# A change to a kernel

A Trainium2 kernel in raw Bass. Each change is traced through the code before it is run; then its result is given, and at the end why.

## The inputs

From the reference program:

~~~python
D_MODEL = 1024
BATCH = 1
SEQ = 256
DEPTH = 1
D_MIX = D_MODEL
D_CONV = D_MIX // 2
CONV_GROUPS = 8
D_GLA = D_MIX - D_CONV
GLA_HEADS = 4
HEAD_V = D_GLA // GLA_HEADS
HEAD_K = HEAD_V // 2
D_GLA_K = GLA_HEADS * HEAD_K
GATE_RANK = 16
GATE_NORMALIZER = 16.0
CHUNK = 64
D_FF = 2816
CONV_WIDTH = 3
EPS = 1e-6
SPLIT_SIZES = (D_CONV, D_CONV, D_CONV,
               D_GLA_K, D_GLA_K, D_GLA, D_GLA,
               GATE_RANK, GATE_RANK)
D_IN = sum(SPLIT_SIZES)
DEPTH_2 = 2
HEAD_DIM = 64
N_HEADS_TOTAL = D_MODEL // HEAD_DIM
N_HEADS_FOX = N_HEADS_TOTAL // 2
N_HEADS_SB = N_HEADS_TOTAL - N_HEADS_FOX
N_HEADS_SWA = N_HEADS_TOTAL
N_KV_SWA = max(1, N_HEADS_SWA // 8)
WINDOW = 128
Q_BLOCK = 128
ROPE_THETA = 500000.0
ROPE_DIM = HEAD_DIM // 4
D_FF_2 = ((8 * D_MODEL // 3 + 127) // 128) * 128
N_EXPERTS = 8
TOP_K = 2
D_FF_EXPERT = 7 * D_MODEL // 2
D_PLE = 256
LN_EPS = 1e-5
N_EVEN = (DEPTH_2 + 1) // 2
N_ODD = DEPTH_2 // 2
DEEPNORM_ALPHA = (2.0 * DEPTH_2) ** 0.25
def setup_inputs(seed=0):
    out = dict(first_inputs(seed))
    for name, value in second_inputs(seed + 1).items():
        if name != "x":
            out[name + "_2"] = value
    return out
def setup_inputs(seed=0):
    import zlib
    import numpy as np
    out = dict(_drawn_inputs(seed))
    spreads = {}
    factors = {'gate_bias_fwd': 3.655, 'gate_bias_bwd': 3.135, 'c_sinks_2': 7.821, 'router_b_2': 6.476}
    for name, (base, spread) in spreads.items():
        noise = np.random.default_rng([zlib.crc32(name.encode()), seed]).standard_normal(out[name].shape)
        drawn = base * np.exp(spread * noise) if base else spread * noise
        out[name] = jnp.asarray(drawn.astype(out[name].dtype))
    for name, factor in factors.items():
        out[name] = (out[name] * factor).astype(out[name].dtype)
    return out
~~~

## The kernel

This version passes the check below. Parts that the changes do not touch are left out, as marked.

~~~python
from contextlib import ExitStack
import concourse.bass as bass
from concourse import mybir
ALU = mybir.AluOpType
ACT = mybir.ActivationFunctionType
F32 = mybir.dt.float32
F32R = mybir.dt.float32r
I32 = mybir.dt.int32
U32 = mybir.dt.uint32
AX_X = mybir.AxisListType.X
P = 128
SEQ, D = 256, 1024
NT = SEQ // P
KD = D // P
NB = 512
RING = 4
# ... lines 17 to 36 left out
N_EXP, D_EXP, D_PLE = 8, 3584, 256
KE = D_EXP // P
ITEMS = N_EXP + 3
ALPHA = 4.0 ** 0.25
SB_SETS = 3
SCW = 3 * P
NEG = -1.0e30
DECAY = 1.0 / 16.0
N_STREAM = ["w_in", "w_out", "w_up", "w_down", "ab_in", "ab_out", "ffn_up", "ffn_down", "ple0", "qkv", "c_out",
            "moe", "ple1"]
def weight_plan(w):
    def wide(m, k, n0, n):
        step = min(k, CHUNK // n) if n < NB else CHUNK // NB
        return (n0, n, [(k0, min(step, k - k0), m) for k0 in range(0, k, step)])
    def project(m, k, n):
        return [wide(m, k, n0, min(NB, n - n0)) for n0 in range(0, n, NB)]
    def gated(m):
        out = []
        for n0 in range(0, D_FF, NB):
            n = min(NB, D_FF - n0)
# ... lines 57 to 66 stand in the diff
        ("ab_in", project(w["ab_in"], KD, AB_IN)), ("ab_out", project(w["ab_out"], KD, D)),
        ("ffn_up", gated(w["ffn_up"])), ("ffn_down", project(w["ffn_down"], KF, D)),
        ("ple0", ple(0)),
        ("qkv", project(w["qkv"], KD, SWA_IN)), ("c_out", project(w["c_out"], KD, D)),
        ("moe", []), ("ple1", ple(1)),
    ]
MOE_PAIRS = D_EXP // NB
# ... lines 74 to 76 left out
def build(nc, a, out, upto="end"):
    weights = dict(
        w_in=a["w_in"][0], w_out=a["w_out"][0], w_up=a["w_up"][0], w_down=a["w_down"][0],
        ab_in=a["ab_w_in_2"][0], ab_out=a["ab_w_out_2"][0], ffn_up=a["ffn_w_gate_up_2"][0],
        ffn_down=a["ffn_w_down_2"][0], qkv=a["c_w_qkv_2"][0], c_out=a["c_w_out_2"][0],
        ple_gate=[a["ple_w_gate_2"][0], a["ple_w_gate_2"][1]],
        ple_proj=[a["ple_w_proj_2"][0], a["ple_w_proj_2"][1]],
# ... lines 84 to 87 left out
    live = set(N_STREAM[:stop])
    phase, chunk0 = {}, {}
    c = b = 0
    for name, blocks in plan:
        phase[name], chunk0[name] = [], c
        for n0, n, pieces in blocks:
            phase[name].append((b, c, n0, n, pieces))
            b, c = b + 1, c + len(pieces)
    N_STATIC = c
    width = {cc + i: n * nk for bl in phase.values() for _, cc, _, n, ps in bl for i, (_, nk, _) in enumerate(ps)}
    LOOPS = {"w_in": (3, 2 * NB), "ab_in": (3, 2 * NB), "w_up": (5, NB), "ffn_up": (5, NB)}
    with ExitStack() as ctx:
        free = [-(-nc.sbuf_base // 64) * 64]
        TOP = 229344
        def nbytes(shape):
            n = 4
            for s in shape[1:]:
                n *= s
            return -(-n // 32) * 32
# ... lines 107 to 113 left out
        def layout(first, *specs):
            made = []
            for name, shape, dt in specs:
                made.append(at(name, shape, dt, first))
                first += nbytes(shape)
            return made
        sems = {}
        def S(name):
            if name not in sems:
                sems[name] = ctx.enter_context(nc.semaphore(name))
            return sems[name]
# ... lines 125 to 141 left out
        stat = sb("stat", [P, 16])
        bn = sb("bn", [P, NT, 2, 6])
# ... lines 144 to 147 left out
        at_phase = at_xt + 2 * nbytes([P, KD, SEQ])
        xt_hi, xt_lo = layout(at_xt, ("xt_hi", [P, KD, SEQ], F32R), ("xt_lo", [P, KD, SEQ], F32R))
        (junk,) = layout(at_xt, ("junk", [P, NT, D], F32))
        (p0, logd, tmp0, cum, e1, e2, e3, qk0, conv_w, gate_w, dec, ss8) = layout(
            at_phase, ("p0", [P, NT, D_IN], F32), ("logd", [P, NT, NB], F32), ("tmp0", [P, NT, NB], F32),
# ... lines 153 to 155 left out
        o_logd = at_phase + nbytes([P, NT, D_IN])
        (kout, st, lrt) = layout(
            o_logd, ("kout", [P, NT, NB], F32),
            ("st", [P, 2, 2, 2 * NT, P], F32),
            ("lrt", [2 * RANK + 1, SEQ], F32))
        (state, q_half) = layout(
            at_xt, ("state", [P, 4, 4, HEAD_V], F32), ("q_half", [P, 2, 4, SEQ], F32))
        (ht_hi, ht_lo, ug, uv, cw, cw_rows) = layout(
            at_phase, ("ht_hi", [P, KF, SEQ], F32R), ("ht_lo", [P, KF, SEQ], F32R), ("ug", [P, 4, SEQ], F32),
            ("uv", [P, 4, SEQ], F32), ("cw", [P, 3, 2 * KF], F32), ("cw_rows", [2 * KF, 3, P], F32))
        (p1, qk1, pt, stick, mask_fox, neg_head, ct, fbias, lf, cq, smx, mask_sb, keep_sb) = layout(
            at_phase, ("p1", [P, NT, AB_IN], F32), ("qk1", [P, 8, SEQ], F32), ("pt", [P, 2, SCW], F32),
# ... lines 168 to 170 left out
            ("keep_sb", [P, SCW], F32))
        (s_all,) = layout(at_xt, ("s_all", [P, N_AB, SCW], F32))
        (p2, qk2, pt2, mask_swa, kdup, rope, rtmp, smx2, sink, s_more) = layout(
            at_phase, ("p2", [P, NT, SWA_IN], F32), ("qk2", [P, 10, SEQ], F32), ("pt2", [P, 2, SCW], F32),
# ... lines 175 to 183 stand in the diff
            ("mg", [P, NB], F32), ("mh", [P, 2, NB], F32), ("rw", [P, KD, N_EXP], F32))
        (ys_hi, ys_lo, sel, selt, gslot) = layout(
            at_xt, ("ys_hi", [P, D], F32R), ("ys_lo", [P, D], F32R), ("sel", [P, NT, P], F32R),
            ("selt", [P, SEQ], F32R), ("gslot", [P, 1], F32))
        psum = ctx.enter_context(nc.psum_tensor("psum", [P, 8, NB], F32))
        acc = [[psum[:, 2 * s + t, :] for t in range(NT)] for s in range(2)]
        scr = psum[:, 4:8, :]
# ... lines 191 to 200 left out
        R_ITEM = MOE_CHUNKS // RING
        def item_width(k):
            down = MOE_UP_CHUNKS <= k < MOE_CHUNKS
            return NB * MOE_DOWN[(k - MOE_UP_CHUNKS) % len(MOE_DOWN)] if down else CHUNK
# ... lines 205 to 207 left out
        def split_loop(eng, name, body, me=None, unroll=False):
            bl = phase[name]
            if name in LOOPS and not unroll:
                trips, _ = LOOPS[name]
# ... lines 212 to 225 left out
        def wait_used(eng, c, r=0):
            eng.wait_ge(S("w_used"), RING + c + RING * r)
        def wait_evacuated(eng, bb, r=0):
            eng.wait_ge(S(f"acc_free{bb % 2}"), bb // 2 + 2 + r)
        def last_block(name):
            return phase[name][-1][0]
        def wait_phase_evacuated(eng, name):
            wait_evacuated(eng, last_block(name))
            wait_evacuated(eng, last_block(name) - 1)
        def end_chunk(name):
            _, cc, _, _, ps = phase[name][-1]
            return cc + len(ps)
        @block.sync
        def _(sp):
            for t in range(NT):
                sp.dma_start(x[:, t, :], a["x"][0, t * P:(t + 1) * P, :]).then_inc(S(f"x_landed{t}"), 16)
            def load(k, r, src, nk, n):
                sp.wait_ge(S("lo_ready"), k + 1 + RING * r)
                sp.dma_start(w_raw[:, k % RING, 0:nk * n].rearrange("p (k n) -> p k n", n=n), src)\
                  .then_inc(S(f"w_landed{k % RING}"), 16)
            def loads(name, r0=0):
                def body(blocks, r):
                    for _, cc, n0, n, ps in blocks:
                        for i, (k0, nk, m) in enumerate(ps):
                            load(cc + i, r + r0, m[k0 * P:(k0 + nk) * P, sl(ncol(name, n0, r), n)]
                                 .rearrange("(k p) n -> p k n", p=P), nk, n)
                split_loop(sp, name, body)
            for name in N_STREAM[:min(stop, 11)]:
                loads(name)
            if "moe" in live:
                def expert(e, r):
                    k = N_BEFORE_MOE
                    for j in range(MOE_PAIRS):
                        for n0 in (j * NB, D_EXP + j * NB):
                            for k0 in (0, 4):
                                load(k, r, moe_up[bass.ds(e, 1), k0 * P:(k0 + 4) * P, n0:n0 + NB]
                                     .rearrange("e (k p) n -> p (e k) n", p=P), 4, NB)
                                k += 1
                    for n0 in (0, NB):
                        k0 = 0
                        for nk in MOE_DOWN:
                            load(k, r, moe_down[bass.ds(e, 1), k0 * P:(k0 + nk) * P, n0:n0 + NB]
                                 .rearrange("e (k p) n -> p (e k) n", p=P), nk, NB)
                            k, k0 = k + 1, k0 + nk
                with sp.Fori(0, N_EXP) as i:
                    expert(i, i * R_ITEM)
                sp.wait_ge(S("routed"), 1)
                n_items = sp.value_load(route_i[0:1, 3:4], min_val=N_EXP, max_val=ITEMS)
                for j in range(ITEMS - N_EXP):
                    with sp.If(n_items > N_EXP + j):
                        e = sp.value_load(route_i[0:1, j:j + 1], min_val=0, max_val=N_EXP - 1)
                        expert(e, (N_EXP + j) * R_ITEM)
# ... lines 278 to 286 stand in the diff
            return scr[:, 2 * (c_ % 2) + i // 4, (i % 4) * P:(i % 4 + 1) * P]
        gains = [("norm_mix_pre", 0), ("norm_mix_post", 0), ("norm_ffn_pre", 0), ("norm_ffn_post", 0),
                 ("ln_mix_g_2", 0), ("ln_mix_b_2", 0), ("ln_ffn_g_2", 0), ("ln_ffn_b_2", 0),
                 ("ln_mix_g_2", 1), ("ln_mix_b_2", 1), ("ln_ffn_g_2", 1), ("ln_ffn_b_2", 1)]
        @block.gpsimd
        def _(pool):
            def one(ins):
                pool.drain()
            def gain_row(i):
# ... lines 296 to 298 left out
                pool.dma_start(gain[:, i % 2, :], a[g][l:l + 1, :].broadcast_to([P, D]))\
# ... lines 300 to 319 left out
            for src, r, cc in (("gate_up_fwd", 0, 0), ("gate_up_bwd", RANK, N_GK)):
                pool.dma_start(gate_w[r:r + RANK, cc:cc + N_GK], a[src][0]).then_inc(S("gate_w_landed"), 16)
            for src, cc in (("gate_bias_fwd", 0), ("gate_bias_bwd", N_GK)):
                pool.dma_start(gate_w[2 * RANK:2 * RANK + 1, cc:cc + N_GK], a[src]).then_inc(S("gate_w_landed"), 16)
# ... lines 324 to 331 left out
            for bb in (0, 1, 2):
                wait_evacuated(pool, bb)
# ... lines 334 to 336 left out
            one(pool.tensor_tensor(gc, gc, gv, ALU.mult))
            pool.memset(gv, 0.0)
            one(pool.memset(ya, 0.0))
            for dst, src in ((gv[1:P, :, :], gc[0:P - 1, :, :]), (gv[0:1, 1:2, :], gc[P - 1:P, 0:1, :]),
                             (ya[0:P - 1, :, :], gc[1:P, :, :]), (ya[P - 1:P, 0:1, :], gc[0:1, 1:2, :])):
                pool.dma_start(dst, src).then_inc(S("shift_landed"), 16)
            pool.wait_ge(S("shift_landed"), 64)
            for dst, tap in ((ya, 2), (gv, 0), (gc, 1)):
                for t in range(NT):
                    pool.tensor_tensor(dst[:, t, :], dst[:, t, :], conv_w[:, tap, :], ALU.mult)
            one(None)
            one(pool.tensor_tensor(gv, gv, gc, ALU.add))
            one(pool.tensor_tensor(ya, ya, gv, ALU.add))
            pool.tensor_tensor(ya, ya, p0[:, :, C_GB:C_GB + D_HALF], ALU.mult).then_inc(S("ya_ready"), 1)
# ... lines 351 to 356 stand in the diff
            if "ab_in" in live:
                for i in (4, 5):
                    gain_row(i)
                wait_phase_evacuated(pool, "w_down")
# ... lines 361 to 368 left out
                    keep(t[:, SEQ:SCW], [[1, P]], -1, -1, fill)
                keep(neg_head[:], [[1, N_AB], [0, P]], 0, -1, 0.0)
                keep(neg_head[:], [[-1, N_AB], [0, P]], 0, 1, 0.0)
                pool.drain().then_inc(S("ab_masks_ready"), 1)
# ... lines 373 to 382 stand in the diff
                pool.dma_start(rope[:], a["rope"].rearrange("c (t p) n -> p c t n", p=P)).then_inc(S("rope_landed"), 16)
                pool.dma_start(sink[:], a["c_sinks_2"].broadcast_to([P, N_SWA])).then_inc(S("sink_landed"), 16)
                one(pool.memset(mask_swa[:], 0.0))
                keep(mask_swa[:, 0:P], [[-1, P]], 0, 1, NEG)
                keep(mask_swa[:, P:SCW], [[-1, SEQ]], P, 1, NEG)
                keep(mask_swa[:, P:SCW], [[1, SEQ]], -1, -1, NEG)
                pool.drain().then_inc(S("swa_mask_ready"), 1)
            if "moe" in live:
                for i in (10, 11):
# ... lines 392 to 400 stand in the diff
            for s in range(2):
                act.sem_inc(S(f"acc_free{s}"), 1)
            def copy(o, i, func=ACT.Copy, **kw):
                return act.activation(o, i, func, **kw)
            def round_chunk(k, r, n):
                act.wait_ge(S(f"w_landed{k % RING}"), 16 * (k // RING + 1) + 16 * r)
                wait_used(act, k - RING + 1, r)
                copy(w_hi[:, k % RING, 0:n], w_raw[:, k % RING, 0:n]).then_inc(S("hi_ready"), 1)
            def round_to(c, r=0):
                while me.chunk < (c if me.looping else min(c, me.cap)):
                    round_chunk(me.chunk, r, CHUNK if me.looping else width[me.chunk])
                    me.chunk += 1
            def root(n):
                act.wait_ge(S("ms_ready"), n + 1)
                copy(stat[:, 2:4], stat[:, 0:2], ACT.Sqrt).then_inc(S("root_ready"), 1)
            def operand(m):
                for j in range(4):
                    act.wait_ge(S("t_ready"), 4 * m + j + 1)
                    copy(xt_hi[:, 4 * (j % 2):4 * (j % 2) + 4, (j // 2) * P:(j // 2 + 1) * P],
                         scr[:, j, :].rearrange("p (k n) -> p k n", n=P)).then_inc(S("xt_hi_ready"), 1)
            def evacuate(name, dst):
                def body(blocks, r):
                    for bb, cc, n0, n, ps in blocks:
                        round_to(cc + len(ps) + 2, r)
                        wait_used(act, cc + len(ps), r)
                        for t in range(NT):
                            i = copy(dst[:, t, sl(ncol(name, n0, r), n)], acc[bb % 2][t][:, 0:n])
                        i.then_inc(S(f"acc_free{bb % 2}"), 1)
# ... lines 429 to 435 left out
            def squares(name):
                for bb, cc, n0, n, ps in phase[name]:
                    round_to(cc + len(ps) + 2)
                    wait_used(act, cc + len(ps))
# ... lines 440 to 457 left out
            copy(lrt[0:2 * RANK, :], scr[0:2 * RANK, 0, 0:SEQ]).then_inc(S("lrt_ready"), 1)
            act.wait_ge(S("qk_t"), 1)
            copy(qk0[:, 0:2, :], scr[:, 1, :].rearrange("p (f n) -> p f n", n=SEQ), scale=HEAD_K ** -0.5)
            copy(qk0[:, 2:4, :], scr[:, 2, :].rearrange("p (f n) -> p f n", n=SEQ)).then_inc(S("qk0_ready"), 1)
# ... lines 462 to 474 left out
            for t in range(NT):
                act.wait_ge(S("kout_t"), t + 1)
                copy(kout[:, t, :], scr[:, 3 * t, :]).then_inc(S("kout_ready"), 1)
# ... lines 478 to 530 left out
            if "ab_in" in live:
# ... lines 532 to 535 left out
                for g in range(2):
                    for tile in range(4):
                        act.wait_ge(S("ab_t"), 4 * g + tile + 1)
                        copy(qk1[:, 2 * tile:2 * tile + 2, :], scr[:, tile, :].rearrange("p (f n) -> p f n", n=SEQ),
# ... lines 540 to 560 left out
            def up_gated(blocks, r):
                (bg, cg, n0, n, _), (bv, cv, _, _, _) = blocks
                j, nc_ = n0 // NB, n // P
                round_to(cv + 2)
                wait_used(act, cv)
                if j:
                    act.wait_ge(S("h_ready"), KP + j)
                copy(ug[:, 0:nc_, :], acc_tall(bg % 2, nc_), ACT.Silu).then_inc(S(f"acc_free{bg % 2}"), 1)
# ... lines 569 to 595 stand in the diff
                operand(7)
                evacuate("qkv", p2)
                for j in range(3):
                    act.wait_ge(S("swa_t"), j + 1)
                    nb = 4 if j < 2 else 2
                    if j < 2:
                        copy(qk2[:, 4 * j:4 * j + 4, :], scr[:, 2 * (j % 2):2 * (j % 2) + 2, :]
                             .rearrange("p b (f n) -> p (b f) n", n=SEQ), scale=DH ** -0.5)\
                            .then_inc(S("qk2_ready"), 1)
                    else:
                        copy(qk2[:, 8:10, :], scr[:, 0, :].rearrange("p (f n) -> p f n", n=SEQ))\
# ... lines 607 to 616 left out
            def take_item(n, k, r):
                act.wait_ge(S("gathered"), 3 * n + 1)
                copy(xg_hi[:], scr[:, 2:4, :].rearrange("p b (k n) -> p (b k) n", n=P)).then_inc(S("xg_hi_ready"), 1)
                rounds(k, k + 2, r)
                act.wait_ge(S("gathered"), 3 * n + 3)
                copy(selt[:], scr[:, 2, 0:SEQ])
                copy(gslot[:], scr[:, 2, SEQ:SEQ + 1]).then_inc(S("selt_ready"), 1)
            def item(i):
# ... lines 625 to 641 left out
                for n in range(2):
# ... lines 643 to 645 left out
                    wait_used(act, c0 + end, r)
                    copy(ys_hi[:, n * NB:(n + 1) * NB], psum[:, 4 + n, :], scale=gslot[:, 0:1])\
                        .then_inc(S("ys_hi_ready"), 1)
                take_item(i + 1, k, r)
# ... lines 650 to 655 stand in the diff
                n_items = act.value_load(route_i[0:1, 3:4], min_val=N_EXP, max_val=ITEMS)
                rounds(0, 2, 0)
                take_item(0, 2, 0)
                with act.Fori(0, ITEMS) as i:
                    with act.If(i < n_items):
# ... lines 661 to 664 left out
            if "ple1" in live:
                me.chunk += RING
                ple(1, 10, n_items * R_ITEM)
        @block.vector
        def _(dve):
            me = Place()
            dve.sem_inc(S("lo_ready"), RING)
            TT, STT, TS = dve.tensor_tensor, dve.scalar_tensor_tensor, dve.tensor_scalar
            used_rows = [0]
            def split_chunk(k, r, n):
                dve.wait_ge(S("hi_ready"), k + 1 + RING * r)
                TT(w_lo[:, k % RING, 0:n], w_raw[:, k % RING, 0:n], w_hi[:, k % RING, 0:n].bitcast(F32), ALU.subtract)\
                    .then_inc(S("lo_ready"), 1)
            def round_to(c, r=0):
                while me.chunk < (c if me.looping else min(c, me.cap)):
                    split_chunk(me.chunk, r, CHUNK if me.looping else width[me.chunk])
                    me.chunk += 1
            def operand(m):
                for j in range(4):
                    dve.wait_ge(S("xt_hi_ready"), 4 * m + j + 1)
                    o = (slice(None), slice(4 * (j % 2), 4 * (j % 2) + 4), slice((j // 2) * P, (j // 2 + 1) * P))
                    TT(xt_lo[o], scr[:, j, :].rearrange("p (k n) -> p k n", n=P), xt_hi[o].bitcast(F32), ALU.subtract)\
# ... lines 687 to 698 left out
            def rms_before(n, i):
# ... lines 700 to 702 left out
                for t in range(NT):
                    STT(y[:, t, :], x[:, t, :], stat[:, 4 + t:5 + t], g, ALU.mult, ALU.mult)
                    dve.drain().then_inc(S("t_source"), 1)
                dve.sem_inc(S("gain_used"), 1)
            def rms_after(n, i, name, done):
                dve.wait_ge(S("sq_ready"), 2 * (n + 1))
                TT(stat[:, 6:8], stat[:, 8:10], stat[:, 10:12], ALU.add)
# ... lines 710 to 712 left out
                for t in range(NT):
                    for bb, _, n0, w_, _ in phase[name]:
                        k = STT(y[:, t, n0:n0 + w_], acc[bb % 2][t], stat[:, 4 + t:5 + t], g[:, n0:n0 + w_], ALU.mult, ALU.mult)
                        if t == NT - 1:
                            k.then_inc(S(f"acc_free{bb % 2}"), 1)
                    dve.drain()
                    TT(x[:, t, :], x[:, t, :], y[:, t, :], ALU.add)
                    dve.drain().then_inc(S(done), 1)
                dve.sem_inc(S("gain_used"), 1)
            def add_half(h, part):
                cols = slice(h * NB, (h + 1) * NB)
                for t in range(NT):
                    k = STT(x[:, t, cols], x[:, t, cols], ALPHA, part(t), ALU.mult, ALU.add)
                dve.drain()
                for t in range(NT):
                    dve.bn_stats(bn[:, t, h, :], x[:, t, cols])
            def follow_add(name):
                for bb, cc, n0, n, ps in phase[name]:
                    round_to(cc + len(ps) + 2)
# ... lines 732 to 738 stand in the diff
                dve.drain()
                TS(stat[:, 0:2], stat[:, 9:12:2], LN_EPS, None, ALU.add)
# ... lines 741 to 747 stand in the diff
                dve.sem_inc(S("gain_used"), 2)
            def follow(name):
                def body(blocks, r):
                    for bb, cc, n0, n, ps in blocks:
                        round_to(cc + len(ps) + 2, r)
# ... lines 753 to 755 left out
            round_to(2)
# ... lines 757 to 761 left out
            STT(logd[:], psum[:, 0:2, :], 0.0, tmp0[:], ALU.min, ALU.subtract).then_inc(S("logd_ready"), 1)
# ... lines 763 to 767 left out
            for d, last in ((0, GLA_CHUNK - 1), (1, 0)):
                for f in (2 * d, 2 * d + 1):
                    v = chunks(cum[:])[:, f, :, :]
                    i = TT(chunks(e3[:])[:, f, :, :], v[:, :, last:last + 1].broadcast_to([P, 4, GLA_CHUNK]), v, ALU.subtract)
# ... lines 772 to 777 left out
            for n, (e, q) in enumerate(((e1, 0), (e2, 2), (e3, 2))):
# ... lines 779 to 791 left out
            for step in range(3):
                for g in range(4):
                    src, dst = (step, step + 1) if g < 2 else (3 - step, 2 - step)
# ... lines 795 to 800 left out
            dve.sem_inc(S("state_ready"), 1)
            dve.sem_inc(S("e2_free"), 1)
# ... lines 803 to 805 left out
            TS(ss8[:, 0, :], ss8[:, 2, :], 1.0 / HEAD_V, RMS_EPS, ALU.mult, ALU.add).then_inc(S("o_ms"), 1)
# ... lines 807 to 829 left out
            def up_conv(blocks, r):
                (bg, cg, n0, n, _), (bv, cv, _, _, _) = blocks
                j, nc_ = n0 // NB, n // P
                def outer_taps(h, u, bb):
# ... lines 834 to 840 left out
                    dve.sem_inc(S(f"acc_free{bb % 2}"), 1)
                round_to(cv + 2)
                outer_taps(0, ug, bg)
                dve.sem_inc(S("gate_conv"), 1)
# ... lines 845 to 850 left out
            def split_h(q, j, nc_):
                dve.wait_ge(S("ht_hi_ready"), q + 1)
                o = (slice(None), slice(4 * j, 4 * j + nc_))
                TT(ht_lo[o], uv[:, 0:nc_, :], ht_hi[o].bitcast(F32), ALU.subtract).then_inc(S("ht_ready"), 1)
# ... lines 855 to 901 left out
            if "ab_in" in live:
# ... lines 903 to 918 left out
                wide = lambda m: m[:].unsqueeze(1).broadcast_to([P, 2, SCW])
                def softplus(g):
# ... lines 921 to 924 left out
                    TT(s_, s_, wide(keep_sb), ALU.mult)
                    dve.drain().then_inc(S("sb_sp"), 1)
                def masked_exponents(g):
                    dve.wait_ge(S("sb_exponent"), g + 1)
                    TT(stick[:, g % SB_SETS], sb_banks(g), wide(mask_sb), ALU.add)
# ... lines 930 to 943 left out
                dve.sem_inc(S("t_source"), NT)
            if "ab_out" in live:
                operand(4)
                follow_add("ab_out")
                layer_norm(4, 4)
            def up_gated(blocks, r):
                (bg, cg, n0, n, _), (bv, cv, _, _, _) = blocks
                j, nc_ = n0 // NB, n // P
                round_to(cv + (cv - cg) + 2)
                wait_evacuated(dve, bg)
                wait_used(dve, cv + (cv - cg))
                dve.drain()
# ... lines 956 to 982 stand in the diff
                dve.sem_inc(S("ple_x"), 1)
            if "qkv" in live:
                dve.sem_inc(S("t_source"), NT)
                operand(7)
# ... lines 987 to 992 left out
                for t in range(NT):
                    cs = [rope[:, k, t, :].unsqueeze(1).broadcast_to([P, 18, ROPE_HALF]) for k in range(2)]
                    for k, (v, f) in enumerate(((x1, 0), (x2, 1), (x2, 0), (x1, 1))):
                        TT(rt[k][:, t], v[:, t], cs[f], ALU.mult)
                dve.drain()
                TT(x1, rt[0], rt[1], ALU.subtract)
                TT(x2, rt[2], rt[3], ALU.add)
# ... lines 1000 to 1010 left out
                dve.sem_inc(S("t_source"), NT)
# ... lines 1012 to 1026 left out
            def take_item(n, k, r):
                dve.wait_ge(S("gathered"), 3 * n + 2)
                dve.tensor_copy(xg_lo[:], scr[:, 0:2, :].rearrange("p b (k n) -> p (b k) n", n=P)).then_inc(S("xg_ready"), 1)
                splits(k, k + 2, r)
            def item(i):
                c0, r = N_BEFORE_MOE, i * R_ITEM
                for j in range(MOE_PAIRS):
# ... lines 1034 to 1040 left out
                    TT(mh[:, j % 2, :], mg[:], psum[:, 2 * (j % 2) + 1, :], ALU.mult).then_inc(S("mh_ready"), 1)
# ... lines 1042 to 1047 left out
                for n in range(2):
# ... lines 1049 to 1052 left out
                    o = slice(n * NB, (n + 1) * NB)
                    STT(ys_lo[:, o], psum[:, 4 + n, :], gslot[:, 0:1], ys_hi[:, o].bitcast(F32), ALU.mult, ALU.subtract)\
                        .then_inc(S("ys_ready"), 1)
                for t in range(NT):
                    dve.wait_ge(S("scattered"), 2 * i + t + 1)
                    TT(y[:, t, :], y[:, t, :], psum[:, 2 * t:2 * t + 2, :].rearrange("p b n -> p (b n)"), ALU.add)\
                        .then_inc(S("y_added"), 1)
                take_item(i + 1, k, r)
                dve.drain()
            def lo_h(i, j):
                dve.wait_ge(S("mh_hi_ready"), MOE_PAIRS * i + j + 1)
                TT(mh_lo[:, 4 * j:4 * j + 4, :], psum[:, 6 + j % 2, :].rearrange("p (k n) -> p k n", n=P),
                   mh_hi[:, 4 * j:4 * j + 4, :].bitcast(F32), ALU.subtract).then_inc(S("mh_split"), 1)
# ... lines 1066 to 1071 left out
            cnt, over, over_before, pick, tmp8, eid8, one8 = (row8(k) for k in range(7))
            eidf = route[:, 226:230]
            cur = route[:, 230:234]
            idxf = route[:, 234:250].rearrange("p (t e) -> p t e", e=8)
            if "moe" in live:
# ... lines 1077 to 1089 stand in the diff
                for t in range(NT):
                    dve.max(top8[:, t, :], logits[:, t, :])
                dve.drain()
                TT(gap.unsqueeze(2), top8[:, :, 1:2], top8[:, :, 0:1], ALU.subtract)
# ... lines 1094 to 1102 left out
                TT(selm, hot1, hot2, ALU.add)
                dve.drain().then_inc(S("chosen"), 1)
                dve.wait_ge(S("top_exp"), 1)
                TS(g2, gap_e, 1.0, None, ALU.add)
# ... lines 1107 to 1109 left out
                TT(g2, g1, gap_e, ALU.mult)
                dve.drain()
                for hot, g in ((hot1, g1), (hot2, g2)):
                    TT(hot, hot, g.unsqueeze(2).broadcast_to([P, NT, N_EXP]), ALU.mult)
                dve.drain()
                TT(comb, hot1, hot2, ALU.add)
                dve.wait_ge(S("ranks"), 1)
                TS(rank1, scr[:, 1, 0:NT * N_EXP].rearrange("p (t e) -> p t e", e=N_EXP), 1.0, None, ALU.add)
                dve.tensor_copy(cnt, scr[:, 1, 16:24])
                dve.drain()
                TT(rank1, rank1, selm, ALU.mult)
                TS(over, cnt, float(P), None, ALU.is_gt)
# ... lines 1122 to 1124 left out
                TS(sc[:, :, 0:N_EXP], rank1, -1.0, None, ALU.add)
                dve.tensor_copy(cc_[:, :, 0:N_EXP], comb)
                dve.drain()
                TT(over_before, over_before, over, ALU.subtract)
                dve.reduce_sum(eidf[:, 3:4], over, AX_X)
                dve.drain()
                TS(eidf[:, 3:4], eidf[:, 3:4], float(N_EXP), None, ALU.add)
                for k in range(ITEMS - N_EXP):
                    TS(pick, over_before, float(k), None, ALU.is_equal)
                    dve.drain()
                    TT(pick, pick, over, ALU.mult)
                    dve.drain()
                    TT(tmp8, pick, eid8, ALU.mult)
                    dve.drain()
                    dve.reduce_sum(eidf[:, k:k + 1], tmp8, AX_X)
                    for src, dst in ((rank1, sc), (comb, cc_)):
                        TT(hot1, src, pick.unsqueeze(1).broadcast_to([P, NT, N_EXP]), ALU.mult)
# ... lines 1142 to 1144 left out
                    TS(sc[:, :, N_EXP + k], sc[:, :, N_EXP + k], -1.0 - P, None, ALU.add)
# ... lines 1146 to 1148 left out
                n_items = dve.value_load(route_i[0:1, 3:4], min_val=N_EXP, max_val=ITEMS)
                select(0)
                splits(0, 2, 0)
                take_item(0, 2, 0)
                with dve.Fori(0, ITEMS) as i:
                    with dve.If(i < n_items):
# ... lines 1155 to 1170 stand in the diff
            mm = pe.matmul
            def products(bl, r, hi, lo, r4=None, used=None):
                bb, cc, n0, n, ps = bl
                ra = 0 if r4 is not None else r
                rc = r if r4 is None else r4
                pe.wait_ge(S(f"acc_free{bb % 2}"), bb // 2 + 1 + ra)
                kmax = ps[-1][0] + ps[-1][1] - 1
                for i, (k0, nk, _) in enumerate(ps):
                    slot = (cc + i) % RING
                    pe.wait_ge(S("lo_ready"), RING + cc + i + 1 + RING * rc)
                    if used:
                        used(k0)
                    for kk in range(nk):
                        k = k0 + kk
                        wh = w_hi[:, slot, kk * n:(kk + 1) * n]
                        wl = w_lo[:, slot, kk * n:(kk + 1) * n]
                        for t in range(NT):
                            o = acc[bb % 2][t][:, 0:n]
                            mm(o, hi(k, t), wh, start=(k == 0), stop=False)
                            mm(o, hi(k, t), wl, start=False, stop=False)
                            m = mm(o, lo(k, t), wh, start=False, stop=(k == kmax))
                    m.then_inc(S("w_used"), 1)
            def products_t(bl, r):
                bb, cc, n0, n, ps = bl
                pe.wait_ge(S(f"acc_free{bb % 2}"), bb // 2 + 1 + r)
                for i, (k0, nk, _) in enumerate(ps):
                    slot = (cc + i) % RING
                    pe.wait_ge(S("lo_ready"), RING + cc + i + 1 + RING * r)
# ... lines 1199 to 1209 left out
            xh = lambda k, t: xt_hi[:, k, t * P:(t + 1) * P]
            xl = lambda k, t: xt_lo[:, k, t * P:(t + 1) * P]
            hh = lambda k, t: ht_hi[:, k, t * P:(t + 1) * P]
            hl = lambda k, t: ht_lo[:, k, t * P:(t + 1) * P]
            def turn(o, i):
                return pe.transpose(o, i, ident[:])
# ... lines 1216 to 1409 left out
                weigh(1)
                exponents(3)
                weigh(2)
                weigh(3)
# ... lines 1414 to 1437 stand in the diff
                operand(7, x)
                project("qkv", xh, xl)
                pe.wait_ge(S("rotated"), 1)
                for j in range(3):
                    if j == 2:
                        pe.wait_ge(S("qk2_ready"), 1)
                    for f in range(4 if j < 2 else 2):
                        for t in range(NT):
                            src = p2[:, t, (4 * j + f) * P:(4 * j + f + 1) * P] if j < 2 else \
                                kdup[:, t, f, :, :].rearrange("p u n -> p (u n)")
                            o = (f % 2) * SEQ + t * P
                            i = turn(scr[:, (2 * j if j < 2 else 0) + f // 2, o:o + P], src)
# ... lines 1450 to 1456 left out
            if "c_out" in live:
                operand(8, y)
                project("c_out", xh, xl)
            def gather(part, b0):
                for k in range(KD):
# ... lines 1462 to 1472 left out
            def item(i):
                c0, r = N_BEFORE_MOE, i * R_ITEM
                pe.wait_ge(S("xg_ready"), i + 1)
                def chunk(k, o, hi, lo, k0, nk, first, last):
                    pe.wait_ge(S("lo_ready"), RING + c0 + k + 1 + RING * r)
# ... lines 1478 to 1494 left out
                for j in range(MOE_PAIRS):
                    if j >= 2:
                        pe.wait_ge(S("mh_ready"), MOE_PAIRS * i + j - 1)
                    else:
                        pe.wait_ge(S("y_added"), 2 * i + j + 1)
                    for h in range(2):
                        for u in range(2):
                            chunk(4 * j + 2 * h + u, psum[:, 2 * (j % 2) + h, :], xg_hi, xg_lo, 4 * u, 4, 0, KD - 1)
# ... lines 1503 to 1516 left out
                for t in range(NT):
                    for n in range(2):
                        for q, part in enumerate((ys_hi, ys_lo)):
                            m = mm(psum[:, 2 * t + n, :], selt[:, t * P:(t + 1) * P], part[:, n * NB:(n + 1) * NB],
# ... lines 1521 to 1525 left out
            if "moe" in live:
                operand(9, x)
                pe.wait_ge(S("rw_landed"), 16)
                for t in range(NT):
                    for k in range(KD):
                        for q, part in enumerate((xt_hi, xt_lo)):
# ... lines 1532 to 1537 stand in the diff
                mm(scr[:, 1, 8:16], ones[:], sm(0), start=True, stop=False)
                mm(scr[:, 1, 8:16], tri_excl[:], sm(1), start=False, stop=True)
                mm(scr[:, 1, 16:24], ones[:], sm(0), start=True, stop=False)
                mm(scr[:, 1, 16:24], ones[:], sm(1), start=False, stop=True).then_inc(S("ranks"), 1)
# ... lines 1542 to 1547 stand in the diff
                with pe.Fori(0, ITEMS) as i:
                    with pe.If(i < n_items):
# ... lines 1550 to 1555 stand in the diff
        "p_2", "ln_mix_g_2", "ln_mix_b_2", "ln_ffn_g_2", "ln_ffn_b_2", "ab_w_in_2", "ab_b_f_2", "ab_w_out_2",
        "c_w_qkv_2", "c_sinks_2", "c_w_out_2", "ffn_w_gate_up_2", "ffn_w_down_2", "router_w_2", "router_b_2",
        "moe_w_gate_up_2", "moe_w_down_2", "ple_w_gate_2", "ple_w_proj_2"]
UPTO = "end"
def kernel(**inputs):
# ... lines 1561 to 1573 left out
    out = nc.dram_tensor("out", (1, SEQ, D), F32, kind="ExternalOutput").ap()
# ... lines 1575 to 1577 left out
~~~

## The check

Each version is built for the chip and then run in the instruction-level simulator with its race detector on. The run must end, and the outputs must be finite and agree with the reference within bounds. A version can fail by a data race, a semaphore race, a deadlock, NaN or inf, wrong values, a read of memory that it has not written, or a refusal by the build. The simulator fills memory that was never written with NaN and refuses most reads of bytes that still belong to an earlier tile.

## Change 1, to the kernel above

~~~diff
--- before.py
+++ after.py
@@ -57,10 +57,8 @@
             out += [wide(m, KD, n0, n), wide(m, KD, D_FF + n0, n)]
         return out
     def ple(i):
-        out = []
-        for n0 in range(0, D, NB):
-            out += [wide(w["ple_gate"][i], KD, n0, NB), wide(w["ple_proj"][i], D_PLE // P, n0, NB)]
-        return out
+        return [wide(w["ple_proj"][i], D_PLE // P, n0, NB) for n0 in range(0, D, NB)] + \
+            [wide(w["ple_gate"][i], KD, n0, NB) for n0 in range(0, D, NB)]
     return [
         ("w_in", project(w["w_in"], KD, D_IN)), ("w_out", project(w["w_out"], KD, D)),
         ("w_up", gated(w["w_up"])), ("w_down", project(w["w_down"], KF, D)),
@@ -175,9 +173,10 @@
             ("mask_swa", [P, SCW], F32), ("kdup", [P, NT, N_KV, 2, DH], F32),
             ("rope", [P, 2, NT, ROPE_HALF], F32), ("rtmp", [P, 4, NT, 18 * ROPE_HALF], F32),
             ("smx2", [P, 2, 6, NT, 8], F32), ("sink", [P, N_SWA], F32), ("s_more", [P, N_AB, SCW], F32))
-        (pn, ppt_hi, ppt_lo, sig) = layout(
-            at_phase, ("pn", [P, NT, D_PLE], F32), ("ppt_hi", [P, 2, SEQ], F32R), ("ppt_lo", [P, 2, SEQ], F32R),
-            ("sig", [P, NT, NB], F32))
+        (pn, ppt_hi, ppt_lo) = layout(
+            TOP - 3 * nbytes([P, NT, D_PLE]), ("pn", [P, NT, D_PLE], F32), ("ppt_hi", [P, 2, SEQ], F32R),
+            ("ppt_lo", [P, 2, SEQ], F32R))
+        (sig, p_out) = layout(at_phase, ("sig", [P, 2, NT, NB], F32), ("p_out", [P, NT, D], F32))
         (xn_hi, xn_lo, xg_hi, xg_lo, mh_hi, mh_lo, mg, mh, rw) = layout(
             at_phase, ("xn_hi", [P, NT, D], F32R), ("xn_lo", [P, NT, D], F32R), ("xg_hi", [P, KD, P], F32R),
             ("xg_lo", [P, KD, P], F32R), ("mh_hi", [P, KE, P], F32R), ("mh_lo", [P, KE, P], F32R),
@@ -278,9 +277,11 @@
                     sp.end_ifs()
                 if "ple1" in live:
                     loads("ple1", n_items * R_ITEM)
-            sp.wait_ge(S("x_done"), 1)
-            sp.dma_start(out[0].rearrange("(t p) n -> p t n", p=P), x[:]).then_inc(S("out_landed"), 16)
-            sp.wait_ge(S("out_landed"), 16)
+            for q in range(2):
+                sp.wait_ge(S("ple_added"), 3 + q)
+                sp.dma_start(out[0, :, q * NB:(q + 1) * NB].rearrange("(t p) n -> p t n", p=P), x[:, :, q * NB:(q + 1) * NB])\
+                  .then_inc(S("out_landed"), 16)
+            sp.wait_ge(S("out_landed"), 32)
         def kv_place(g, c_):
             order = [[(0, 0), (1, 0), (0, 2), (1, 2), (2, 2), (3, 2)], [(0, 1), (1, 1), (2, 3), (3, 3), (2, 1), (3, 1)]]
             i = order[c_ % 2].index((g, c_))
@@ -351,6 +352,7 @@
             if "w_up" in live:
                 pool.wait_ge(S("t_source"), 2 * NT)
                 pool.dma_start(cw_rows[:], a["conv_ffn"][0].rearrange("j (k p) -> k j p", p=P)).then_inc(S("cw_landed"), 16)
+                pool.dma_start(pn[:], a["p_2"][0, 0].rearrange("(t p) n -> p t n", p=P)).then_inc(S("p_landed"), 16)
             gain_row(2)
             if "w_up" in live:
                 gain_row(3)
@@ -373,10 +375,9 @@
             if "ffn_up" in live:
                 for i in (6, 7):
                     gain_row(i)
-            if "ple0" in live:
-                wait_phase_evacuated(pool, "ffn_down")
-                pool.dma_start(pn[:], a["p_2"][0, 0].rearrange("(t p) n -> p t n", p=P)).then_inc(S("p_landed"), 16)
             if "qkv" in live:
+                pool.wait_ge(S("p_t"), 1)
+                pool.dma_start(pn[:], a["p_2"][1, 0].rearrange("(t p) n -> p t n", p=P)).then_inc(S("p_landed"), 16)
                 for i in (8, 9):
                     gain_row(i)
                 pool.wait_ge(S("ple_x"), 1)
@@ -392,9 +393,6 @@
                     gain_row(i)
                 wait_phase_evacuated(pool, "c_out")
                 pool.dma_start(rw[:], a["router_w_2"][0].rearrange("(k p) e -> p k e", p=P)).then_inc(S("rw_landed"), 16)
-            if "ple1" in live:
-                pool.wait_ge(S("moe_x"), 1)
-                pool.dma_start(pn[:], a["p_2"][1, 0].rearrange("(t p) n -> p t n", p=P)).then_inc(S("p_landed"), 16)
         @block.scalar
         def _(act):
             me = Place()
@@ -569,27 +567,31 @@
                 round_to(cv + (cv - cg) + 2)
                 act.wait_ge(S("h_ready"), KP + j + 1)
                 copy(ht_hi[:, 4 * j:4 * j + nc_, :], uv[:, 0:nc_, :]).then_inc(S("ht_hi_ready"), 1)
+            def round_p(i):
+                act.wait_ge(S("p_t"), i + 1)
+                copy(ppt_hi[:], scr[:, 3, :].rearrange("p (k n) -> p k n", n=SEQ)).then_inc(S("ppt_hi_ready"), 1)
             if "ffn_up" in live:
                 operand(5)
+                round_p(0)
                 split_loop(act, "ffn_up", up_gated, me, unroll=True)
             if "ffn_down" in live:
                 pace("ffn_down")
                 root(5)
             def ple(i, m, r=0):
+                blocks = phase[f"ple{i}"]
+                round_to(blocks[0][1] + RING, r)
+                for bb, cc, n0, n, ps in blocks[0:2]:
+                    wait_used(act, cc + len(ps), r)
+                    for t in range(NT):
+                        j = copy(p_out[:, t, n0:n0 + n], acc[bb % 2][t])
+                    j.then_inc(S(f"acc_free{bb % 2}"), 1)
                 operand(m)
-                act.wait_ge(S("p_t"), i + 1)
-                copy(ppt_hi[:], scr[:, 0, :].rearrange("p (k n) -> p k n", n=SEQ)).then_inc(S("ppt_hi_ready"), 1)
-                name = f"ple{i}"
-                for q in range(2):
-                    (bg, cg, _, _, _), (bp, cp, _, _, psp) = phase[name][2 * q:2 * q + 2]
-                    round_to(cp + 1, r)
-                    wait_used(act, cp, r)
-                    if q or i:
-                        act.wait_ge(S("ple_added"), 2 * i + q)
+                for q, (bb, cc, n0, n, ps) in enumerate(blocks[2:4]):
+                    round_to(cc + len(ps) + 2, r)
+                    wait_used(act, cc + len(ps), r)
                     for t in range(NT):
-                        j = copy(sig[:, t, :], acc[bg % 2][t], ACT.Sigmoid)
-                    j.then_inc(S(f"acc_free{bg % 2}"), 1)
-                    round_to(cp + 3, r)
+                        copy(sig[:, q, t, :], acc[bb % 2][t], ACT.Sigmoid).then_inc(S("sig_ready"), 1)
+                    act.drain().then_inc(S(f"acc_free{bb % 2}"), 1)
             if "ple0" in live:
                 ple(0, 6)
             if "qkv" in live:
@@ -650,6 +652,7 @@
             if "moe" in live:
                 operand(9)
                 copy(xn_hi[:], x[:]).then_inc(S("xn_hi_ready"), 1)
+                round_p(1)
                 act.wait_ge(S("top_gap"), 1)
                 copy(route[:, 142:144], route[:, 140:142], ACT.Exp).then_inc(S("top_exp"), 1)
                 act.wait_ge(S("routed"), 1)
@@ -732,7 +735,7 @@
                     wait_used(dve, cc + len(ps))
                     add_half(n0 // NB, lambda t: acc[bb % 2][t])
                     dve.sem_inc(S(f"acc_free{bb % 2}"), 1)
-            def layer_norm(n, i):
+            def layer_norm(n, i, src=x):
                 dve.drain()
                 for t in range(NT):
                     dve.bn_aggr(stat[:, 8 + 2 * t:10 + 2 * t], bn[:, t, :, :])
@@ -741,7 +744,7 @@
                 inverse_root(n)
                 g, b_ = row(i), row(i + 1)
                 for t in range(NT):
-                    STT(x[:, t, :], x[:, t, :], stat[:, 8 + 2 * t:9 + 2 * t], g, ALU.subtract, ALU.mult)
+                    STT(x[:, t, :], src[:, t, :], stat[:, 8 + 2 * t:9 + 2 * t], g, ALU.subtract, ALU.mult)
                     dve.drain()
                     STT(x[:, t, :], x[:, t, :], stat[:, 4 + t:5 + t], b_, ALU.mult, ALU.add)
                     dve.drain().then_inc(S("t_source"), 1)
@@ -956,27 +959,28 @@
                 TT(uv[:, 0:nc_, :], ug[:, 0:nc_, :], acc_tall(bv % 2, nc_), ALU.mult).then_inc(S(f"acc_free{bv % 2}"), 1)
                 dve.drain().then_inc(S("h_ready"), 1)
                 split_h(KP + j, j, nc_)
+            def split_p(i):
+                dve.wait_ge(S("ppt_hi_ready"), i + 1)
+                TT(ppt_lo[:], scr[:, 3, :].rearrange("p (k n) -> p k n", n=SEQ), ppt_hi[:].bitcast(F32), ALU.subtract)\
+                    .then_inc(S("ppt_ready"), 1)
             if "ffn_up" in live:
                 operand(5)
+                split_p(0)
                 split_loop(dve, "ffn_up", up_gated, me, unroll=True)
             if "ffn_down" in live:
                 follow_add("ffn_down")
                 layer_norm(5, 6)
             def ple(i, m, r=0):
+                blocks = phase[f"ple{i}"]
+                round_to(blocks[0][1] + RING, r)
                 operand(m)
-                dve.wait_ge(S("ppt_hi_ready"), i + 1)
-                TT(ppt_lo[:], scr[:, 0, :].rearrange("p (k n) -> p k n", n=SEQ), ppt_hi[:].bitcast(F32), ALU.subtract)\
-                    .then_inc(S("ppt_ready"), 1)
-                for q in range(2):
-                    (bg, cg, n0, _, _), (bp, cp, _, _, psp) = phase[f"ple{i}"][2 * q:2 * q + 2]
-                    round_to(cp + 3, r)
-                    wait_evacuated(dve, bg)
-                    wait_used(dve, cp + 1, r)
+                for q, (bb, cc, n0, n, ps) in enumerate(blocks[2:4]):
+                    round_to(cc + len(ps) + 2, r)
                     for t in range(NT):
-                        j = TT(sig[:, t, :], sig[:, t, :], acc[bp % 2][t], ALU.mult)
-                    j.then_inc(S(f"acc_free{bp % 2}"), 1)
-                    dve.drain()
-                    TT(x[:, :, n0:n0 + NB], x[:, :, n0:n0 + NB], sig[:], ALU.add)
+                        dve.wait_ge(S("sig_ready"), 4 * i + 2 * q + t + 1)
+                        TT(sig[:, q, t, :], sig[:, q, t, :], p_out[:, t, n0:n0 + n], ALU.mult)
+                        dve.drain()
+                        TT(x[:, t, n0:n0 + n], x[:, t, n0:n0 + n], sig[:, q, t, :], ALU.add)
                     dve.drain().then_inc(S("ple_added"), 1)
             if "ple0" in live:
                 ple(0, 6)
@@ -1077,13 +1081,14 @@
                 operand(9)
                 dve.wait_ge(S("xn_hi_ready"), 1)
                 TT(xn_lo[:], x[:], xn_hi[:].bitcast(F32), ALU.subtract)
-                dve.memset(y[:], 0.0)
+                TS(y[:], x[:], ALPHA, None, ALU.mult)
                 dve.memset(slotc[:, NT * ITEMS:], 0.0)
                 dve.sem_inc(S("y_added"), 2)
                 dve.memset(one8, 1.0)
                 dve.tensor_copy(eid8, slot_row[:, 0:N_EXP])
                 dve.wait_ge(S("logits"), 1)
                 dve.wait_ge(S("rb_landed"), 16)
+                split_p(1)
                 TT(logits, scr[:, 0, 0:NT * N_EXP].rearrange("p (t e) -> p t e", e=N_EXP),
                    rb_row[:].unsqueeze(1).broadcast_to([P, NT, N_EXP]), ALU.add)
                 dve.drain()
@@ -1155,16 +1160,14 @@
                         item(i)
                     dve.end_ifs()
                 me.cap = N_STATIC
-                dve.sem_inc(S("moe_x"), 1)
-                for h in range(2):
-                    add_half(h, lambda t: y[:, t, h * NB:(h + 1) * NB])
-                layer_norm(7, 10)
+                for t in range(NT):
+                    for h in range(2):
+                        dve.bn_stats(bn[:, t, h, :], y[:, t, h * NB:(h + 1) * NB])
+                layer_norm(7, 10, y)
             if "ple1" in live:
                 r = n_items * R_ITEM
                 me.chunk += RING
                 ple(1, 10, r)
-            dve.drain()
-            dve.sem_inc(S("x_done"), 1)
         @block.tensor
         def _(pe):
             pe.sem_inc(S("w_used"), RING)
@@ -1414,24 +1417,26 @@
             if "ab_out" in live:
                 operand(4, y)
                 project("ab_out", xh, xl)
+            def turn_p(i):
+                pe.wait_ge(S("p_landed"), 16 * (i + 1))
+                for k in range(2):
+                    for t in range(NT):
+                        j = turn(scr[:, 3, k * SEQ + t * P:k * SEQ + (t + 1) * P], pn[:, t, k * P:(k + 1) * P])
+                j.then_inc(S("p_t"), 1)
             if "ffn_up" in live:
                 operand(5, x)
+                turn_p(0)
                 split_loop(pe, "ffn_up", up)
             if "ffn_down" in live:
                 project("ffn_down", hh, hl, lambda k0: pe.wait_ge(S("ht_ready"), KP + k0 // 4 + 1))
             def ple(i, m, r=0):
+                ph = lambda k, t: ppt_hi[:, k, t * P:(t + 1) * P]
+                pl = lambda k, t: ppt_lo[:, k, t * P:(t + 1) * P]
+                for q in range(2):
+                    products(phase[f"ple{i}"][q], 0, ph, pl, r4=r)
                 operand(m, x)
-                pe.wait_ge(S("p_landed"), 16 * (i + 1))
-                for k in range(2):
-                    for t in range(NT):
-                        j = turn(scr[:, 0, k * SEQ + t * P:k * SEQ + (t + 1) * P], pn[:, t, k * P:(k + 1) * P])
-                j.then_inc(S("p_t"), 1)
-                for q in range(4):
-                    if q == 1:
-                        pe.wait_ge(S("ppt_ready"), i + 1)
-                    hi, lo = (xh, xl) if q % 2 == 0 else (lambda k, t: ppt_hi[:, k, t * P:(t + 1) * P],
-                                                         lambda k, t: ppt_lo[:, k, t * P:(t + 1) * P])
-                    products(phase[f"ple{i}"][q], 0, hi, lo, r4=r)
+                for q in range(2):
+                    products(phase[f"ple{i}"][2 + q], 0, xh, xl, r4=r)
             if "ple0" in live:
                 ple(0, 6)
             if "qkv" in live:
@@ -1532,6 +1537,7 @@
                             m = mm(scr[:, 0, t * N_EXP:(t + 1) * N_EXP], part[:, k, t * P:(t + 1) * P].bitcast(F32), rw[:, k, :],
                                    start=(k == 0 and q == 0), stop=(k == KD - 1 and q == 1))
                 m.then_inc(S("logits"), 1)
+                turn_p(1)
                 pe.wait_ge(S("chosen"), 1)
                 sm = lambda t: route[:, 80 + 8 * t:88 + 8 * t]
                 mm(scr[:, 1, 0:8], tri_excl[:], sm(0), start=True, stop=True)
@@ -1542,6 +1548,7 @@
                 pe.wait_ge(S("routed"), 1)
                 n_items = pe.value_load(route_i[0:1, 3:4], min_val=N_EXP, max_val=ITEMS)
                 pe.wait_ge(S("sel_ready"), 1)
+                pe.wait_ge(S("ppt_ready"), 2)
                 gather(xn_hi, 6)
                 gather(xn_lo, 4)
                 turn_sel(0)
@@ -1550,6 +1557,7 @@
                         item(i)
                     pe.end_ifs()
             if "ple1" in live:
+                pe.wait_ge(S("y_added"), 2 * n_items + 2)
                 ple(1, 10, n_items * R_ITEM)
 _INS = ["x", "norm_mix_pre", "norm_mix_post", "norm_ffn_pre", "norm_ffn_post", "w_in", "conv_a", "gate_up_fwd",
         "gate_bias_fwd", "gate_up_bwd", "gate_bias_bwd", "gla_head_norm", "w_out", "w_up", "conv_ffn", "w_down",
~~~

### Trace

1. The diff in order:
- `weight_plan.ple`: chunk order becomes proj0, proj1, gate0, gate1.
- Layout: `pn`, `ppt_hi`, `ppt_lo` move to `TOP - 3 * 2048`; `sig` doubles; `p_out` is new at `at_phase`.
- Sync: output goes in two halves on `ple_added` 3 and 4.
- Pool: `pn` loads move to `w_up` and `qkv`.
- ACT: `round_p` is split off; `ple` evacuates projections to `p_out`, then writes sigmoids with `sig_ready`.
- DVE: `layer_norm` takes `src`; `split_p`; `ple` works from SBUF; `y` starts as ALPHA*x.
- PE: `turn_p` in `scr[:, 3]`; projections run before `operand`; `ppt_ready` 2 and `y_added` waits are added.

2. Plan. A 512-wide chunk holds 4 k-tiles, consistent with the MoE loads of 4. Each projection is one piece of 2 (width 1024) and each gate is two pieces of 4. With c0 as first chunk: c0, c0+1, then c0+2..3, then c0+4..5. The total stays 6 chunks and 4 blocks, so later numbering does not move.

3. Do the MoE lookaheads still match `ple1`? `me.chunk += RING` shows four chunks rounded ahead. They are now widths 1024, 1024, 2048, 2048; before they were 2048, 2048, 1024, 2048. A full-width rounding of a narrow chunk touches stale but written upper bytes left in that ring slot by earlier chunks, and `n=512` with two k-tiles never reads them. `round_to(blocks[0][1] + RING, r)` then adds nothing for `ple1`. Agrees.

4. Space at the top. `nbytes([P,2,256])` = 2048, so the three tiles occupy 223200 to 229344. The MoE layout adds up to 16384+8192+28672+2048+4096+256 = 59648 bytes, so it stays clear if `at_phase` is at most 163552. The lines that fix `at_phase` are left out; visible large buffers (three weight rings of 32768, `x`, `y`, `gain`, two `xt` halves) sum to about 139000 before the small tables and the base. No overlap follows from the printed lines. The `ht` layout, about 55300 bytes, is smaller.

5. `pn` loads. The first follows `pool.wait_ge(S("t_source"), 2 * NT)`, when the first mixer's buffers are spent. The second follows `p_t` 1, incremented by the last of four transposes reading `pn`; matmuls finish in program order, as the Trainium skill's TensorE page states. PE had already waited `p_landed` 16, so 32 cannot be met by a mixture. Nothing PE needs before `turn_p(0)` sits behind pool's `p_t` wait: gains 6 and 7 and earlier are issued before it.

6. Does `turn_p(0)` overwrite `scr[:, 3]` while DVE still reads it for `xt_lo`? PE's `operand` body is left out, but the printed `products` contains no wait for `xt_lo`, and products follow `operand` directly, so the operand wait must precede them inside it. ACT then reads bank 7 after `p_t`, DVE after `ppt_hi_ready`, so those two do not meet in the bank. The next writers of the bank are `operand(6)`, behind `t_source` of `layer_norm(5)`, later than `split_p(0)` on DVE.

7. The removed `ppt_ready` wait before the projections: what orders `ppt_lo` for `ple(0)`? PE's preceding `ffn_down` waits `ht_ready` at `KP + k0 // 4 + 1`. DVE produces those counts in `split_h`, after `split_p(0)` and after the `dve.drain()` in `up_gated`. DVE itself had waited `ppt_hi_ready`, covering `ppt_hi`. For `ple(1)`, `pe.wait_ge(S("ppt_ready"), 2)` is explicit. Both reads have an order.

8. Accumulators. proj0 and gate0 share a parity, proj1 and gate1 the other. Each block gets one `acc_free`: from the second `p_out` copy, or from `act.drain()` after the sigmoids. gate0's `bb//2+1` needs proj0's increment, so its matmuls start after the copies. The earlier increments from DVE's `follow_add` precede the projections because PE waited for them.

9. Deadlock in `ple(0)`. ACT leaves `root(5)`, then `round_to(c0+4)`: chunk c0+3 needs c0-1 used, which `ffn_down` does. PE multiplies c0 and c0+1; ACT copies out; DVE after its layer norm splits to c0+4 and enters `operand(6)`. At q=0 both go to c0+6 (needs c0 and c0+1 used, done); at q=1 to c0+8 (needs c0+2, c0+3 used, gate0). Loads need splits four back, done in the previous trip. No cycle.

10. SBUF reuse. `sig` covers 0..8191 and `p_out` 8192..16383 from `at_phase`, on top of `ht_hi` for `ple0`. ACT writes `p_out` after `wait_used` on projections that PE ran after the last `ht_hi` read. For `ple1` it lies on `xn_lo`, last read by the final gather, earlier on PE. `qkv` writing `p2` over them comes behind `t_source` incremented after DVE's last drain.

11. DVE `ple`: `sig_ready` reaches 1..4 in `ple0`, 5..8 in `ple1`; the wait `4*i+2*q+t+1` gives 1,2,3,4 and 5..8. `p_out` is older on ACT, and its `acc_free` fed the gates that fed the sigmoids. Each multiply is drained before the add. The adds to `x` follow `operand(m)`'s `xt_hi_ready` waits, so PE has finished transposing `x`.

12. MoE. `turn_p(1)` writes bank 7 after logits; `gather(xn_hi, 6)` uses banks 6 and 7 but comes after `ppt_ready` 2. ACT needs `p_t` 2, PE needs `p_landed` 32 loaded long before, and DVE's `split_p(1)` needs ACT only. It closes without a cycle.

13. `y` = ALPHA*x, then item sums: the same sum as the removed `add_half`. Statistics come from `y` after the item's closing `dve.drain()`; `layer_norm(7, 10, y)` computes (y-mean)*g, then times the root plus b. Same values.

14. Can `ple1` projections overwrite banks 0..3 while DVE adds the last scatter? `y_added` starts at 2 and gains 2 per item, so the wait for `2 * n_items + 2` is exactly the last addition. `operand(10)` on banks 4..7 is behind `t_source`, itself behind ACT's `root(7)`, after ACT's last `take_item`.

15. Output. `ple_added` is 2 after `ple0`, 3 and 4 in `ple1`, each after a drain covering both t. The columns sent are not written again, and 32 covers both DMAs.

16. The riskiest new access is the projection's read of `ppt_lo` in `ple0` without its own wait, closed by `ht_ready` in `ffn_down`. The remaining doubt is the unprinted `at_phase`. No fault was found; the forecast is a pass.

Verdict before the run: it passes the check (chance of passing: 83 in 100).

### Result

The version passed the check.

## Why change 1 passed

A near version failed with a data race:

~~~text
PsumBankConflict: PSUM bank conflict (core 0): PE WRITE(psum) and the earlier DVE READ(psum) both use PSUM bank 2, partitions 0-31, and nothing orders them: the earlier instruction is DVE instruction #1122 and engine PE is only synchronized with DVE instructions through #1120.
Prior Instruction I-4503 : DVE TensorTensor wait:S[scattered]>=R[DVE_tmp_4496] out=[dt.float32@y_53_set+1024:[[2048, 128], [1, 1024]]] in=[dt.float32@y_53_set+1024:[[2048, 128], [1, 1024]], dt.float32@psum_set+1024:[[4096, 128], [1, 1024]]] op=AluOpType.add  update:S[y_added]++1
[cut]
~~~

From that version to this one:

~~~diff
--- before.py
+++ after.py
@@ -1558,4 +1558,5 @@
                     pe.end_ifs()
             if "ple1" in live:
+                pe.wait_ge(S("y_added"), 2 * n_items + 2)
                 ple(1, 10, n_items * R_ITEM)
 _INS = ["x", "norm_mix_pre", "norm_mix_post", "norm_ffn_pre", "norm_ffn_post", "w_in", "conv_a", "gate_up_fwd",
~~~

The place that could break most easily is the early start of the `ple1` projections. Change 1 moves them ahead of `operand(m, x)` in PE's `ple`, so they no longer stand behind `t_source` of the last layer norm. They write `acc`, banks 0 to 3, while DVE still adds the last item's scatter with `TT(y[:, t, :], y[:, t, :], psum[:, 2 * t:2 * t + 2, :]...)`, which reads banks 2 and 3 for t=1.

The `acc_free` wait in `products` does not cover this: its counts come from earlier blocks' evacuations, and the printed MoE adds increment `y_added` instead. The line that covers it is `pe.wait_ge(S("y_added"), 2 * n_items + 2)`: DVE starts the count at 2 and each item adds 2, so the value is reached only by the last add.

The near version lacked that one line. Its message names a PE write against the DVE add into `y` at bank 2, the instruction with `update:S[y_added]++1`, and says PE was synchronized with DVE only through #1120, the read being #1122. The rule comes from the message and from the Trainium skill's PSUM page: two engines on one bank and quadrant must be ordered, reads against writes included; on trn2 the hardware raises an error instead of stalling.

The trace in hindsight. The forecast was right. Step 14 decided it: it named banks 0 to 3, the scatter add and the count `2 * n_items + 2`, and the near version's message shows that very pair. Step 16 ranked the `ppt_lo` read as riskiest; no run here tested that read without its order. Step 4 left `at_phase` open and step 6 inferred a wait inside PE's unprinted `operand` body; the pass reports no fault at either place.

To carry over. When matmuls are moved ahead of a step that used to hold them back, list every engine still reading or writing the PSUM banks they write, and check that a wait covers the last of those accesses, not only the bank's usual free count.
